# A change to a kernel

A Trainium2 kernel in Tile. Each change is traced through the code before it is run; then its result is given, and at the end why.

## The inputs

From the reference program:

~~~python
D_MODEL = 1024
BATCH = 1
SEQ = 1024
DEPTH = 2
CHUNK = 64
SB_BLOCK = 128
EPS = 1e-6
GLA_HEADS = 4
GLA_HEAD_K = 64
GLA_HEAD_V = 128
GLA_DK = GLA_HEADS * GLA_HEAD_K
GLA_DV = GLA_HEADS * GLA_HEAD_V
GLA_GATE_RANK = 16
GLA_GATE_NORMALIZER = 16.0
SB_HEADS = 8
SB_HEAD_DIM = 64
SB_D = SB_HEADS * SB_HEAD_DIM
MIX_WIDTH = GLA_DV + SB_D
IN_WIDTH = 2 * GLA_DK + 2 * GLA_DV + GLA_GATE_RANK + 3 * SB_D
CONV_WIDTH = 31
D_FF = -(-8 * D_MODEL // (3 * 256)) * 256
N_EVEN = (DEPTH + 1) // 2
N_ODD = DEPTH // 2
kernel_name = "hybrid_gla_stickbreaking_conformer_trunk"
_drawn_inputs = setup_inputs
def setup_inputs(seed: int = 0) -> dict:
    key = jax.random.key(seed)
    ks = iter(jax.random.split(key, 32))
    def nrm(shape, scale):
        return jax.random.normal(next(ks), shape, jnp.float32) * scale
    def gain(shape):
        return 1.0 + nrm(shape, 0.05)
    return {
        "x": nrm((BATCH, SEQ, D_MODEL), 1.0),
        "mix_norm": gain((DEPTH, D_MODEL)),
        "ffn_norm": gain((DEPTH, D_MODEL)),
        "hy_w_in": nrm((N_EVEN, D_MODEL, IN_WIDTH), D_MODEL ** -0.5),
        "hy_w_gate2": nrm((N_EVEN, GLA_GATE_RANK, GLA_DK), GLA_GATE_RANK ** -0.5),
        "hy_b_gate": nrm((N_EVEN, GLA_DK), 0.1),
        "hy_gla_norm": gain((N_EVEN, GLA_HEAD_V)),
        "hy_sb_q_norm": gain((N_EVEN, SB_HEAD_DIM)),
        "hy_sb_k_norm": gain((N_EVEN, SB_HEAD_DIM)),
        "hy_w_out": nrm((N_EVEN, MIX_WIDTH, D_MODEL), MIX_WIDTH ** -0.5),
        "cv_w_pw1": nrm((N_ODD, D_MODEL, 2 * D_MODEL), D_MODEL ** -0.5),
        "cv_b_pw1": nrm((N_ODD, 2 * D_MODEL), 0.02),
        "cv_w_dw": nrm((N_ODD, CONV_WIDTH, D_MODEL), CONV_WIDTH ** -0.5),
        "cv_b_dw": nrm((N_ODD, D_MODEL), 0.02),
        "cv_ln_g": gain((N_ODD, D_MODEL)),
        "cv_ln_b": nrm((N_ODD, D_MODEL), 0.02),
        "cv_w_pw2": nrm((N_ODD, D_MODEL, D_MODEL), D_MODEL ** -0.5),
        "cv_b_pw2": nrm((N_ODD, D_MODEL), 0.02),
        "ffn_w_gate": nrm((DEPTH, D_MODEL, D_FF), D_MODEL ** -0.5),
        "ffn_w_up": nrm((DEPTH, D_MODEL, D_FF), D_MODEL ** -0.5),
        "ffn_w_down": nrm((DEPTH, D_FF, D_MODEL), D_FF ** -0.5),
    }
def setup_inputs(seed=0):
    import zlib
    import numpy as np
    out = dict(_drawn_inputs(seed))
    spreads = {}
    factors = {'hy_b_gate': 2.747,
     'hy_sb_q_norm': 5.062,
     'hy_sb_k_norm': 5.589,
     'cv_b_pw1': 5.86,
     'cv_b_dw': 3.184,
     'cv_ln_b': 6.247,
     'cv_b_pw2': 3.855,
     'hy_gla_norm': 2.747,
     'cv_ln_g': 2.872}
    for name, (base, spread) in spreads.items():
        noise = np.random.default_rng([zlib.crc32(name.encode()), seed]).standard_normal(out[name].shape)
        drawn = base * np.exp(spread * noise) if base else spread * noise
        out[name] = __import__('jax').numpy.asarray(drawn.astype(out[name].dtype))
    for name, factor in factors.items():
        out[name] = (out[name] * factor).astype(out[name].dtype)
    return out
~~~

## The kernel

This version passes the check below. Parts that the changes do not touch are left out, as marked.

~~~python
from contextlib import ExitStack
import concourse.bass as bass
import concourse.tile as tile
from concourse import mybir
from concourse.masks import make_identity
from concourse._compat import with_exitstack
F32 = mybir.dt.float32
F32R = mybir.dt.float32r
I32 = mybir.dt.int32
BF16 = mybir.dt.bfloat16
AF = mybir.ActivationFunctionType
ALU = mybir.AluOpType
DVE = mybir.EngineType.DVE
PSUM = bass.MemoryType.PSUM
DRAM = bass.MemoryType.DRAM
P = 128
D = 1024
T = 1024
NK = D // P
NT = T // P
# ... lines 21 to 27 stand in the diff
LN_EXP_SET = 6
SIGMOID_SET = 2
BACC = dict(dynamic_dma_scratch_size=1024)
def r32(ap):
    return ap.bitcast(F32)
@with_exitstack
def trunk(ctx, tc, x, mix_norm, ffn_norm, hy_w_in, hy_w_gate2, hy_b_gate, hy_gla_norm,
          hy_sb_q_norm, hy_sb_k_norm, hy_w_out, cv_w_pw1, cv_b_pw1, cv_w_dw, cv_b_dw,
          cv_ln_g, cv_ln_b, cv_w_pw2, cv_b_pw2, ffn_w_gate, ffn_w_up, ffn_w_down, out):
# ... lines 37 to 39 left out
    const = ctx.enter_context(tc.tile_pool(name="const", bufs=1))
    hold = ctx.enter_context(tc.tile_pool(name="hold", bufs=1))
    dram = ctx.enter_context(tc.tile_pool(name="dram", bufs=1, space=DRAM))
    ident = const.tile([P, P], F32, name="ident")
    make_identity(nc, ident)
# ... lines 45 to 65 left out
    mixg = [va[:, 8 * l:8 * l + 8] for l in range(2)]
    gq, gk, g_gla, b_gate = va[:, 16:17], va[:, 17:18], va[:, 18:19], va[:, 19:21]
    ffng = [vb[:, 8 * l:8 * l + 8] for l in range(2)]
    b_pw1, b_dw, ln_g, ln_b = vb[:, 16:32], vb[:, 32:40], vb[:, 40:48], vb[:, 48:56]
    def split(hi, lo, src, scale=None, eng=None):
        if scale is None:
            nc.scalar.copy(hi, src)
            (eng or nc.vector).tensor_sub(lo, src, r32(hi))
        else:
            nc.scalar.mul(hi, src, scale)
            nc.vector.scalar_tensor_tensor(lo, src, scale, r32(hi), op0=ALU.mult, op1=ALU.subtract)
    small = ctx.enter_context(tc.tile_pool(name="small", bufs=2))
    weights_es = ctx.enter_context(ExitStack())
    raw_p = weights_es.enter_context(tc.tile_pool(name="raw", bufs=2))
    ws_p = weights_es.enter_context(tc.tile_pool(name="ws", bufs=8))
# ... lines 81 to 88 left out
        for _ in range(3):
# ... lines 90 to 94 left out
    def h_tile(name):
        return hold.tile([P, NK, TH], F32R, name=name, tag="h", bufs=4)
    ACT2, BOTH = [nc.scalar.mul] * 2, [nc.scalar.mul, nc.vector.tensor_scalar_mul]
    def norm_stats(xt, junk, name):
        ss = small.tile([P, 8], F32, name=f"ss_{name}", tag="ss")
        s4 = small.tile([P, 4], F32, name=f"s4_{name}", tag="s4")
        rs = small.tile([P, 4], F32, name=f"rs_{name}", tag="rs")
        for i in range(4):
            for j in range(2):
                nc.scalar.activation(junk[i][j], xt[i][:, 512 * j:512 * j + 512], AF.Square,
                                     accum_out=ss[:, 4 * j + i:4 * j + i + 1])
        nc.vector.tensor_add(s4, ss[:, 0:4], ss[:, 4:8])
        inv_sqrt(rs, s4, 1.0 / D, name)
        return rs
# ... lines 109 to 113 left out
        hi, lo = h_tile(f"hh_{name}"), h_tile(f"hl_{name}")
# ... lines 115 to 120 left out
    def load_cols(w, c0, name, n=256):
        raw = raw_p.tile([P, NK, n], F32, name=f"raw_{name}", tag="raw")
        nc.sync.dma_start(raw, w[:, c0:c0 + n].rearrange("(k p) c -> p k c", p=P))
        return raw
    def load_rows(w, r0, n, j, name):
        raw = raw_p.tile([P, n, 512], F32, name=f"raw_{name}", tag="raw")
        nc.sync.dma_start(raw, w[r0:r0 + P * n, 512 * j:512 * j + 512].rearrange("(k p) c -> p k c", p=P))
        return raw
    def parts(raw_ap, name, shape=(P, NK, P)):
        hi = ws_p.tile(list(shape), F32R, name=f"wh_{name}", tag="ws")
        lo = ws_p.tile(list(shape), F32R, name=f"wl_{name}", tag="ws")
        split(hi, lo, raw_ap, eng=weight_engine[0])
        return hi, lo
    weight_engine = [nc.vector]
    def interleave(main, filler):
        res, done = [], 0
        for i, step in enumerate(main):
            res.append(step)
            n = (len(filler) * (i + 1)) // len(main)
            res += filler[done:n]
            done = n
        return res
    marks = []
    def run(steps):
        ready = [s for s in steps if isinstance(s, tuple)]
        got = {}
        def fetch():
            if ready:
                s = ready.pop(0)
                got[id(s)] = s[0]()
        fetch()
        for s in steps:
            if isinstance(s, tuple):
                w = got.pop(id(s))
                fetch()
                s[1](w)
                marks.append(next(i for i in reversed(nc.cur_bb.bb.instructions) if i.engine == DVE))
            else:
                s()
    def mm3(ps, sh, sl, mh, ml, first, last, **kw):
        nc.tensor.matmul(ps, sh, mh, start=first, stop=False, **kw)
        nc.tensor.matmul(ps, sh, ml, start=False, stop=False, **kw)
        nc.tensor.matmul(ps, sl, mh, start=False, stop=last, **kw)
    def down(w, r0, acts, xt, tiles, ps, tag, j, name):
        n = len(acts)
        def weights():
            raw = load_rows(w, r0, n, j, f"{name}{j}")
            wts = []
            for q in range(0, n, 2):
                m = min(2, n - q)
                hi, lo = parts(raw[:, q:q + m, :], f"{name}{j}{q}", (P, m, 512))
                wts += [(hi[:, e, :], lo[:, e, :]) for e in range(m)]
            return wts
        def body(wts):
            cs = slice(512 * j, 512 * j + 512)
            for i in tiles:
                po = ps.tile([P, 512], F32, name=f"po_{i}_{j}", tag=tag)
                for q in range(n):
                    ah, al = acts[q]()(i)
                    mm3(po, ah, al, *wts[q], q == 0, q == n - 1)
                nc.vector.tensor_add(xt[i][:, cs], xt[i][:, cs], po)
# ... lines 182 to 206 stand in the diff
                            mm3(pm, w[0][:, k, :], w[1][:, k, :], hT()[0][:, k, :], hT()[1][:, k, :],
                                k == 0, k == k0 + 3, skip_group_check=True)
# ... lines 209 to 215 stand in the diff
                prod = pr[1]
            else:
                sigmoid(s, pr[0])
                nc.vector.tensor_mul(s, s, pr[0])
                prod = s
            nc.vector.tensor_mul(prod, s, pr[1])
# ... lines 222 to 237 stand in the diff
                          mybir.DependencyInfo(mybir.DependencyClass.NoSync, mybir.DependencyReason.DATA),
                          reason="activation tables")
    table, users = [], []
    def load_set(set_id):
        ld = nc.scalar.add_instruction(mybir.InstLoadActFuncSet(
            name=nc.get_next_instruction_name(), engine=mybir.EngineType.Activation, act_func_set_id=set_id,
            ins=[], outs=[])).ins
        for i in users + table:
            behind(ld, i)
        users.clear()
        table[:] = [ld]
    def act_in_set(*a, **k):
        i = nc.scalar.activation(*a, **k).ins
        for ld in table:
            behind(i, ld)
        users.append(i)
# ... lines 254 to 256 left out
    dr = lambda name, shape: dram.tile(shape, F32, name=name)
    sr_d = dr("sr_d", [4, P, T])
    gq_d = dr("gq_d", [P, 2, T])
    ke_d = dr("ke_d", [P, 2, T])
    gv_d = dr("gv_d", [T, 512])
    q_d = dr("q_d", [4, P, T])
# ... lines 263 to 269 stand in the diff
            t = x_tile(f"xr{i}")[:, 0:D]
            nc.sync.dma_start(t, xin[i * P:(i + 1) * P, :])
            xres[i] = t
    def out_project(h, ps, ft):
        oT = []
        def load(g):
            if not oT:
                oT.extend((h_tile(f"oTh{h}"), h_tile(f"oTl{h}")))
            for c in range(4 * g, 4 * g + 4):
                o = ft(f"ot{c}{h}")
                nc.sync.dma_start(o, o_d[c, :, TH * h:TH * h + TH])
                split(oT[0][:, c, :], oT[1][:, c, :], o)
        res = []
        for g in (1, 0):
            acts = [lambda c=c: lambda i: (oT[0][:, c, sub(i)], oT[1][:, c, sub(i)]) for c in range(4 * g, 4 * g + 4)]
            res.append(lambda g=g: load(g))
            res += [down(hy_w_out[0], 512 * g, acts, xres, range(4 * h, 4 * h + 4), ps, "b", j, f"wo{g}{h}")
                    for j in range(2)]
        return res
    with ExitStack() as es:
        ftp = es.enter_context(tc.tile_pool(name="ft1", bufs=5))
        tp = es.enter_context(tc.tile_pool(name="t1", bufs=8))
        bcp = es.enter_context(tc.tile_pool(name="bc1", bufs=6))
        wtp = es.enter_context(tc.tile_pool(name="wt1", bufs=2))
        gp = es.enter_context(tc.tile_pool(name="g1", bufs=1))
        psp = es.enter_context(tc.tile_pool(name="ps1", bufs=1, space=PSUM))
        class Ps:
            BUFS = {"a": 2, "b": 2, "zw": 3, "o": 1}
            def tile(self, shape, dt, name, tag):
                return psp.tile(shape, dt, name=name, tag=tag, bufs=self.BUFS[tag])
        ps = Ps()
        psum = lambda tag, name: ps.tile([P, 512], F32, name, tag)
        ft = lambda name: ftp.tile([P, 512], F32, name=name, tag="ft")
# ... lines 303 to 334 left out
        hT = []
# ... lines 336 to 341 left out
            def weights():
                raw = load_cols(w_in, c0, f"{name}{h}")
                return [parts(raw[:, :, P * c:P * c + P], f"{name}{h}{c}") for c in range(2)]
            def body(ws):
                for c, w in enumerate(ws):
                    pm = psum("a", f"pm_{name}_{c}{h}")
                    for k in range(NK):
                        mm3(pm, w[0][:, k, :], w[1][:, k, :], hT[h][0][:, k, :], hT[h][1][:, k, :],
                            k == 0, k == NK - 1)
                    consume(c, pm)
# ... lines 352 to 410 left out
            def weights():
                raw = load_cols(w_in, 512 + 256 * c, f"gv{c}{h}")
                return [parts(raw[:, 4 * kk:4 * kk + 4, :], f"gv{c}{h}{kk}", (P, 4, 256)) for kk in range(2)]
            def body(ws):
                for i in range(4 * h, 4 * h + 4):
                    pm = psum("a", f"pm_gv{c}{i}")[:, 0:256]
                    hh, hl = hT[i // 4]
                    for k in range(NK):
                        wh, wl = ws[k // 4]
                        mm3(pm, hh[:, k, sub(i)], hl[:, k, sub(i)], wh[:, k % 4, :], wl[:, k % 4, :],
                            k == 0, k == NK - 1)
                    vt = ft(f"gv_{c}{i}")[:, 0:256]
                    nc.scalar.copy(vt, pm)
                    nc.sync.dma_start(gv_d[P * i:P * i + P, 256 * c:256 * c + 256], vt)
# ... lines 425 to 596 left out
        def gla_tile(i):
# ... lines 598 to 618 left out
            for n in range(2):
                pu = psum(gt[n], f"pu{i}{n}")
                rw = slice(64 * n, 64 * n + 64)
                for c in range(2):
                    cs = slice(256 * c, 256 * c + 256)
                    ks = slice(P * c, P * c + P)
# ... lines 625 to 632 left out
            on = gp.tile([P, 512], F32, name=f"on{i}", tag="on", bufs=4)
            gla_o[i] = on
            for c in range(2):
                po = psum(gt[2], f"pgo{i}{c}")
# ... lines 637 to 644 left out
        def gla_out(i):
            on = gla_o[i]
            tk = slice(P * i, P * i + P)
            ss = gp.tile([P, 4], F32, name=f"gss{i}", tag="gss", bufs=2)
# ... lines 649 to 652 left out
            rs = gp.tile([P, 4], F32, name=f"grs{i}", tag="grs", bufs=2)
            inv_sqrt(rs, ss, 1.0 / P, f"g{i}")
            nc.vector.tensor_mul(on.rearrange("p (h v) -> p h v", h=4), on.rearrange("p (h v) -> p h v", h=4),
                                 rs.unsqueeze(2).to_broadcast([P, 4, P]))
            sr = t_tile(f"ssr{i}")
            nc.sync.dma_start(sr.rearrange("p (c t) -> p c t", c=4), sr_d[:, :, tk].rearrange("c p t -> p c t"))
            pt = psum("zw", f"pot{i}")
            for hd in range(4):
                nc.tensor.transpose(pt[:, P * hd:P * hd + P], on[:, P * hd:P * hd + P], ident)
            nc.vector.scalar_tensor_tensor(sr, pt, g_gla, sr, op0=ALU.mult, op1=ALU.mult)
# ... lines 663 to 669 left out
        def ffn_in():
            xn = [x_tile(f"xn_f0{i}") for i in range(4)]
            xn = [[t[:, 0:512], t[:, 512:D]] for t in xn]
            hf.extend(norm_half(xres[0:4], xn, norm_stats(xres[0:4], xn, "f00"), ffng[0], ps, ["b"], "f00",
                                BOTH))
        hf = []
        act = lambda name: x_tile(name, F32R)[:, 0:T]
        def first(f):
            def run_first():
                with tc.high_priority(2000):
                    f()
            return run_first
# ... lines 682 to 688 stand in the diff
        lx0, lxa = (lambda: load_x(0)), (lambda: xa.append(load_xa(1)))
        norm1 = lambda: input_norm(1, input_stats(1))
        q, k, v, gv, r = [[[f(p2, h) for h in range(2)] for p2 in range(2)]
                          for f in (sb_q, lambda p2, h: sb_k(p2, h), sb_v, gla_v, gate_r)]
# ... lines 693 to 698 left out
        first_mul = list(last_mul)
        run([q[0][0], lxa, load_columns, k[0][0], norm1, q[1][0], k[1][0], (gate_weights, gla_gate), v[0][0],
             use_sigmoid] + a0[:2] + [v[1][0]] + a0[2:4] + [gkk[0]] + a0[4:6] + [gqq[0]] + a0[6:8] + [gv[0][0]]
            + a0[8:10] + [gv[1][0]] + g0[:1] + a0[10:12] + [r[0][0]] + g0[1:2] + a0[12:14] + [r[1][0]] + g0[2:3]
# ... lines 703 to 722 stand in the diff
        u_pairs = lambda name: [[u_tile(f"{name}{i}{j}")[:, 0:512] for j in range(2)] for i in range(4)]
        def norm(h, gcol, name):
# ... lines 725 to 732 stand in the diff
            nc.sync.dma_start(wr[0:TAPS, :], cv_w_dw[0, :, 512 * hh:512 * hh + 512])
            pw = ps.tile([P, 512], F32, name=f"pwd{hh}", tag="n")
            for k in range(4):
                nc.tensor.transpose(pw[:, 32 * k:32 * k + TAPS], wr[0:TAPS, P * k:P * k + P], ident[0:TAPS, 0:TAPS])
            nc.vector.tensor_copy(wd[:, 4 * hh:4 * hh + 4, 0:TAPS],
                                  pw[:, 0:P].rearrange("p (k j) -> p k j", j=32)[:, :, 0:TAPS])
        halo = cp.tile([P, NK, TAPS - 1], F32, name="halo")
        us = {}
        def pw1_steps(h, hT):
            raws = {}
            def weights(c):
                if c % 2 == 0:
                    for t in range(2):
                        raws[t] = load_cols(cv_w_pw1[0], D * t + P * c, f"p{c}{t}{h}")
                return [parts(raws[t][:, :, P * (c % 2):P * (c % 2) + P], f"p{c}{t}{h}") for t in range(2)]
            def chunk(c, ws):
                u = u_tile(f"u{c}{h}")
# ... lines 750 to 755 left out
                for t, w in enumerate(ws):
                    pm = ps.tile([P, 512], F32, name=f"pp{c}{h}{t}", tag="a")
                    for k in range(NK):
                        mm3(pm, w[0][:, k, :], w[1][:, k, :], hT()[0][:, k, :], hT()[1][:, k, :], k == 0, k == NK - 1)
                    pr.append(pm)
                sg = ft(f"sg{c}{h}")
                nc.scalar.activation(sg, pr[1], AF.Sigmoid, bias=b_pw1[:, NK + c:NK + c + 1])
                nc.vector.scalar_tensor_tensor(u[:, TAPS - 1:], pr[0], b_pw1[:, c:c + 1], sg,
                                               op0=ALU.add, op1=ALU.mult)
                if h == 0:
                    nc.gpsimd.tensor_copy(halo[:, c, :], u[:, TH:TH + TAPS - 1])
            return [(lambda c=c: weights(c), lambda ws, c=c: chunk(c, ws)) for c in range(NK)]
        cT, sums = {}, {}
        def conv_steps(h, chunks, on_pool=()):
            def piece(c, j0, j1):
                u = us[h, c]
                if j0 == 0:
                    cT[h, c] = cvp.tile([P, TH], F32, name=f"cv{h}{c}", tag="cv")
                    sums[h, c] = cT[h, c] if c in on_pool else ps.tile([P, TH], F32, name=f"cs{h}{c}", tag="cv")
                acc = sums[h, c]
                for j in range(j0, j1):
                    tap, w = u[:, j:j + TH], wd[:, c, j:j + 1]
# ... lines 778 to 781 left out
                            m = cvp.tile([P, TH], F32, name=f"tap{h}{c}{j}", tag="tap", bufs=2)
# ... lines 783 to 793 left out
        def layer_norm(h, res):
            xn = {}
            def stats(i):
# ... lines 797 to 800 left out
                mv, rs, nb = lv[:, 0:2], lv[:, 2:3], lv[:, 3:4]
                pl = []
                for j in range(2):
                    pt = ps.tile([P, 512], F32, name=f"plt{h}{i}{j}", tag="n")
                    for k in range(4):
                        nc.tensor.transpose(pt[:, sub(k)], cT[h, 4 * j + k][:, sub(i)], ident)
                    nc.vector.bn_stats(bst[:, j, :], pt)
                    pl.append(pt)
                nc.vector.bn_aggr(mv, bst)
                inv_sqrt(rs, mv[:, 1:2], 1.0, f"l{h}{i}")
                nc.vector.scalar_tensor_tensor(nb, mv[:, 0:1], -1.0, rs, op0=ALU.mult, op1=ALU.mult)
                for j in range(2):
                    nc.scalar.activation(xn[i][j], pl[j], AF.Identity, scale=rs, bias=nb)
            def swish(k):
                if k == 0:
                    res.extend((h_tile(f"sh{h}"), h_tile(f"sl{h}")))
                pt = ps.tile([P, 512], F32, name=f"pls{h}{k}", tag="n")
                for i in range(4):
                    nc.tensor.transpose(pt[:, sub(i)], xn[i][k // 4][:, sub(k)], ident)
                s = ft(f"ls{h}{k}")
                nc.scalar.activation(s, pt, AF.Silu, scale=ln_g[:, k:k + 1], bias=ln_b[:, k:k + 1])
                split(res[0][:, k, :], res[1][:, k, :], s)
            return [lambda i=i: stats(i) for i in range(4)] + [lambda k=k: swish(k) for k in range(NK)]
        def pw2(h, sT):
            res = []
            for g in range(2):
                acts = [lambda k=k: lambda i: (sT[0][:, k, sub(i)], sT[1][:, k, sub(i)])
                        for k in range(4 * g, 4 * g + 4)]
                res += [down(cv_w_pw2[0], 512 * g, acts, xres, range(4 * h, 4 * h + 4), ps, "b", j, f"q{g}{h}")
                        for j in range(2)]
            return res
        def add_bias(h):
            bb = act(f"bb{h}").bitcast(F32)
# ... lines 834 to 1002 stand in the diff
_INS = ['x', 'mix_norm', 'ffn_norm', 'hy_w_in', 'hy_w_gate2', 'hy_b_gate', 'hy_gla_norm', 'hy_sb_q_norm',
        'hy_sb_k_norm', 'hy_w_out', 'cv_w_pw1', 'cv_b_pw1', 'cv_w_dw', 'cv_b_dw', 'cv_ln_g', 'cv_ln_b',
        'cv_w_pw2', 'cv_b_pw2', 'ffn_w_gate', 'ffn_w_up', 'ffn_w_down']
def kernel(**inputs):
# ... lines 1007 to 1011 left out
    for name in _INS:
        a = _np.ascontiguousarray(inputs[name])
        arrays[f"in_{name}_dram"] = a
        args.append(nc.dram_tensor(f"in_{name}_dram", a.shape, mybir.dt.from_np(a.dtype), kind="ExternalInput").ap())
    args.append(nc.dram_tensor("out_0_dram", (1, T, D), F32, kind="ExternalOutput").ap())
# ... lines 1017 to 1020 left out
~~~

## The check

Each version is built for the chip and then run in the instruction-level simulator with its race detector on. The run must end, and the outputs must be finite and agree with the reference within bounds. A version can fail by a data race, a semaphore race, a deadlock, NaN or inf, wrong values, a read of memory that it has not written, or a refusal by the build. The simulator fills memory that was never written with NaN and refuses most reads of bytes that still belong to an earlier tile. Tile gives a tile its slot at its first write; tiles of one tag take their slots in the order in which the code first writes them, while other ready work may be reordered; a deadlock over slots is found when the kernel is built.

## Change 1, to the kernel above

~~~diff
--- before.py
+++ after.py
@@ -21,7 +21,7 @@
 TH = T // 2
 DFF = 2816
 NF = DFF // P
-NP = NF // 2
+NPS = (7, NF // 2)
 EPS = 1e-6
 TAPS = 31
 MASKED = -1e30
@@ -182,25 +182,27 @@
         return weights, body
     def sub(i):
         return slice(P * (i % 4), P * (i % 4) + P)
-    def ffn_steps(l, h, hT, xt, ps, ft, act, use_silu, group, last=NF, early=None):
+    def ffn_steps(l, h, hT, xt, ps, ft, act, use_silu, groups, keep=None):
         raws, acts = {}, {}
+        order = [f for g in groups for f in g]
         def weights(f):
-            if f % 2 == 0:
-                n = P * min(2, last - f)
-                raws["g"] = load_cols(ffn_w_gate[l], P * f, f"g{l}{f}{h}", n)
-                raws["u"] = load_cols(ffn_w_up[l], P * f, f"u{l}{f}{h}", n)
-            c0 = P * (f % 2)
-            return [parts(raws[t][:, :, c0:c0 + P], f"{t}{l}_{f}_{h}") for t in ("g", "u")]
+            if f not in raws:
+                n = 2 if f + 1 in order else 1
+                pair = {t: load_cols(w[l], P * f, f"{t}{l}{f}{h}", n * P) for t, w in (("g", ffn_w_gate), ("u", ffn_w_up))}
+                for c in range(n):
+                    raws[f + c] = {t: pair[t][:, :, P * c:P * c + P] for t in pair}
+            return [parts(raws[f][t], f"{t}{l}_{f}_{h}") for t in ("g", "u")]
         def chunk(f, ws):
             nm = f"{l}_{f}_{h}"
+            kept = keep is not None and f < NPS[l]
             pr = []
             for t, w in zip(("g", "u"), ws):
                 pr.append(ps.tile([P, 512], F32, name=f"p{t}{nm}", tag="a"))
-                if early is None:
+                if not kept:
                     for k in range(NK):
                         mm3(pr[-1], w[0][:, k, :], w[1][:, k, :], hT()[0][:, k, :], hT()[1][:, k, :],
                             k == 0, k == NK - 1)
-            if early is not None:
+            if kept:
                 for k0 in (0, 4):
                     for t, (pm, w) in enumerate(zip(pr, ws)):
                         for k in range(k0, k0 + 4):
@@ -209,7 +211,7 @@
                         if k0 == 0:
                             m1 = ft(f"m{t}{nm}")
                             nc.scalar.copy(m1, pm)
-                            nc.sync.dma_start(early[t, f], m1)
+                            nc.sync.dma_start(keep[t, f], m1)
             s = ft(f"s{nm}")
             if use_silu:
                 nc.scalar.activation(s, pr[0], AF.Silu)
@@ -222,16 +224,14 @@
             at = act(f"a{nm}")
             split(at[:, 0:TH], at[:, TH:T], prod)
             acts[f] = lambda i: (at[:, sub(i)], at[:, TH + P * (i % 4):TH + P * (i % 4) + P])
-        steps, late, f = [], [], 0
-        while f < last:
-            n = min(group, last - f)
-            for c in range(f, f + n):
+        steps, late = [], []
+        for g in groups:
+            for q, c in enumerate(g):
                 steps.append((lambda c=c: weights(c), lambda ws, c=c: chunk(c, ws)))
-                if c == f + 1:
+                if q == min(1, len(g) - 1):
                     steps += late
-            late = [down(ffn_w_down[l], P * f, [lambda c=c: acts[c] for c in range(f, f + n)], xt,
-                         range(4 * h, 4 * h + 4), ps, "b", j, f"d{l}_{f}_{h}") for j in range(2)]
-            f += n
+            late = [down(ffn_w_down[l], P * g[0], [lambda c=c: acts[c] for c in g], xt,
+                         range(4 * h, 4 * h + 4), ps, "b", j, f"d{l}_{g[0]}_{h}") for j in range(2)]
         return steps + late
     def behind(later, earlier):
         tc.add_manual_dep(later, earlier.name,
@@ -263,7 +263,7 @@
     k_d = dr("k_d", [4, P, T])
     v_d = dr("v_d", [4, P, NT, P])
     o_d = dr("o_d", [8, P, T])
-    m1_d = dr("m1_d", [2, NP, P, TH])
+    m1_d = [dr(f"m1_d{l}", [2, NPS[l], P, TH]) for l in range(2)]
     xres = [None] * NT
     def load_x(h):
         for i in range(4 * h, 4 * h + 4):
@@ -682,7 +682,8 @@
         a0, a1, g0, g1, o0, o1 = [[first(s) for s in f(h)] for f in (sb_steps, gla_steps, gla_out_steps)
                                   for h in range(2)]
         w0 = out_project(0, ps, lambda name: bcp.tile([P, T], F32, name=name, tag="bc")[:, 0:512])
-        f0 = ffn_steps(0, 0, lambda: hf, xres, ps, ft, act, False, 2)
+        f0 = ffn_steps(0, 0, lambda: hf, xres, ps, ft, act, False,
+                       [[0, 1], [2, 3], [4, 5], [6], [14, 15], [16, 17], [18]], m1_d[0])
         input_norm(0, input_stats(0))
         use_ln_exp = lambda: load_set(LN_EXP_SET)
         use_sigmoid = lambda: load_set(SIGMOID_SET)
@@ -703,20 +704,186 @@
             + a0[14:] + [q[0][1]] + g0[3:] + [v[0][1]] + o0[:2] + [q[1][1]] + o0[2:] + [v[1][1], gkk[1], lx0]
             + w0[0:1] + [gqq[1]] + w0[1:3] + [use_ln_exp, k[0][1], k[1][1], use_sigmoid] + w0[3:4] + [gv[0][1]]
             + w0[4:] + [gv[1][1], r[0][1], r[1][1]]
-            + a1[:2] + [ffn_in] + interleave(f0[:-12], interleave(a1[2:], g1 + o1)) + f0[-12:])
+            + a1[:2] + [ffn_in] + interleave(f0[:-4], interleave(a1[2:], g1 + o1)) + f0[-4:])
     cvp = ctx.enter_context(tc.tile_pool(name="cv2", bufs=8))
+    def psum_pools(es, name, banks):
+        pools = {t: es.enter_context(tc.tile_pool(name=f"{name}{t}", bufs=n, space=PSUM)) for t, n in banks}
+        class Ps:
+            def tile(self, shape, dt, name, tag):
+                return pools[tag].tile(shape, dt, name=name, tag=tag)
+        return Ps()
+    def token_sums(l, hi_lo, ps, tags, ft, tiles, t3=None):
+        hi_lo = [hi_lo, (h_tile(f"hh_f{l}1"), h_tile(f"hl_f{l}1"))]
+        b11, b21, b12, b22 = [[[m[:, k, :] for k in ks] for m in hl] for hl in hi_lo for ks in (range(4), range(4, 8))]
+        t2 = [[cvp.tile([P, TH], F32R, name=f"t2_{l}{m}{k}", tag="cv") for k in range(4)] for m in range(2)]
+        xt, gcol = xres[4:8], ffng[l]
+        xn = [[tiles[2 * i + j] for j in range(2)] for i in range(4)]
+        rs = norm_stats(xt, xn, f"f{l}1")
+        for j in range(2):
+            for i in range(4):
+                BOTH[i % 2](xn[i][j], xt[i][:, 512 * j:512 * j + 512], rs[:, i:i + 1])
+        for k in range(4):
+            pt = []
+            for kk in (k, k + 4):
+                pt.append(ps.tile([P, 512], F32, name=f"pt_f{l}1_{kk}", tag=tags[k % 2]))
+                for i in range(4):
+                    nc.tensor.transpose(pt[-1][:, sub(i)], xn[i][kk // 4][:, sub(kk)], ident)
+            g1, g2 = gcol[:, k:k + 1], gcol[:, k + 4:k + 5]
+            r2, r3 = ft(f"r2_{l}{k}"), ft(f"r3_{l}{k}")
+            r1 = cvp.tile([P, TH], F32, name=f"r1_{l}{k}", tag="tap", bufs=2)
+            sub1 = lambda out, in0, g, in1: nc.vector.scalar_tensor_tensor(out, in0, g, in1, op0=ALU.mult, op1=ALU.subtract)
+            nc.scalar.mul(r2, pt[1], g2)
+            nc.scalar.mul(b22[0][k], pt[1], g2)
+            sub1(r3, pt[0], g1, r2)
+            if t3 is not None:
+                split(b12[0][k], b12[1][k], pt[0], g1)
+            sub1(pt[0], pt[0], g1, r32(b11[0][k]))
+            nc.vector.tensor_sub(r1, pt[0], r32(b11[1][k]))
+            sub1(r2, pt[1], g2, r1)
+            split(t2[0][k], t2[1][k], r2, eng=nc.gpsimd)
+            sub1(b22[1][k], pt[1], g2, r32(b22[0][k]))
+            for t, r in ((t3 or b12, r3), (b11, r1)):
+                split(t[0][k], t[1][k], r, eng=nc.gpsimd)
+        return (b11, t2, t3 or b12, b21, b22), hi_lo[1]
+    def five_products(l, blocks, es, order):
+        NP = NPS[l]
+        pools = {}
+        for nm, bufs in order:
+            pools[nm] = es.enter_context(tc.tile_pool(name=f"{nm}3{l}", bufs=bufs))
+        ap3, sp3, fp3, wp3 = [pools[nm] for nm in ("act", "s", "ft", "w")]
+        ps = psum_pools(es, f"ps3{l}", (("b", 2), ("a", 6)))
+        ft = lambda name: fp3.tile([P, 512], F32, name=name, tag="ft")
+        s_tile = lambda name: sp3.tile([P, 512], F32, name=name, tag="s")
+        act = lambda name: ap3.tile([P, T], F32R, name=name, tag="a")
+        k1, k2 = slice(0, 4), slice(4, 8)
+        t1, t2, t3, t4, b22 = blocks
+        before_t4 = marks[-2]
+        def token_sum4(k):
+            r = ft(f"t4_{l}{k}")
+            i = nc.vector.tensor_add(r, r32(t4[0][k]), r32(t4[1][k]))
+            behind(i.ins, before_t4)
+            nc.vector.tensor_sub(r, r, r32(t2[0][k]))
+            nc.vector.tensor_sub(r, r, r32(t2[1][k]))
+            split(t4[0][k], t4[1][k], r, eng=nc.gpsimd)
+        def product(pm, w, b, first=True, alone=False):
+            for k in range(4):
+                mm3(pm, w[0][:, k, :], w[1][:, k, :], b[0][k], b[1][k], first and k == 0, k == 3,
+                    skip_group_check=not alone)
+        def pair_weights(w, t, f):
+            nm = f"{'gu'[t]}{l}{f}"
+            raw = raw_p.tile([P, 2, NK, P], F32, name=f"raw_{nm}", tag="raw")
+            for e in range(2):
+                c0 = P * (NP * e + f)
+                nc.sync.dma_start(raw[:, e], w[:, c0:c0 + P].rearrange("(k p) c -> p k c", p=P))
+            a1, a2 = raw[:, 0], raw[:, 1]
+            u = ft(f"m{nm}")
+            nc.sync.dma_start(u, m1_d[l][t, f])
+            s1 = wp3.tile([P, 4, P], F32, name=f"s1{nm}", tag="w")
+            nc.vector.tensor_add(s1, a2[:, k1, :], a2[:, k2, :])
+            nc.vector.tensor_sub(a2[:, k1, :], a2[:, k1, :], a1[:, k1, :])
+            nc.vector.tensor_sub(a1[:, k1, :], s1, a1[:, k1, :])
+            nc.vector.tensor_sub(a1[:, k2, :], a1[:, k2, :], a1[:, k1, :])
+            s24, s3a = parts(a1, f"s24{nm}"), parts(a2, f"s3a{nm}")
+            ws1 = ws_p.tile([P, NK, P], F32R, name=f"ws1{nm}", tag="ws")
+            split(ws1[:, k1, :], ws1[:, k2, :], s1)
+            part = lambda w, k: (w[0][:, k, :], w[1][:, k, :])
+            return u, part(s24, k1), part(s3a, k1), (ws1[:, k1, :], ws1[:, k2, :]), part(s24, k2), part(s3a, k2)
+        def pair_products(ws, nm, done):
+            u, s2, s3, s1, s4, a22 = ws
+            pm = lambda i: ps.tile([P, 512], F32, name=f"ps{i}{nm}", tag="a")
+            p1, p3, p2 = pm(1), pm(3), pm(2)
+            product(p1, s2, t2, alone=True)
+            product(p3, s1, t1)
+            nc.vector.tensor_add(u, u, p1)
+            v = ft(f"v{nm}")
+            nc.vector.tensor_add(v, u, p3)
+            product(p2, s3, t3)
+            done(1, 1, p2, v)
+            product(p3, s4, b22, first=False)
+            done(0, 1, p3, u)
+            product(p2, a22, t4, first=False)
+            done(1, 0, p2, u)
+        at = {}
+        def pair_steps(f):
+            s = {}
+            def gate(ws):
+                def done(i, j, pm, add):
+                    s[i, j] = s_tile(f"s{f}{i}{j}")
+                    nc.vector.tensor_add(s[i, j], add, pm)
+                    nc.scalar.activation(s[i, j], s[i, j], AF.Silu)
+                pair_products(ws, f"g{l}{f}", done)
+            def up(ws):
+                def done(i, j, pm, add):
+                    c = ft(f"c{f}{i}{j}")
+                    nc.vector.tensor_add(c, add, pm)
+                    nc.vector.tensor_mul(s[i, j], s[i, j], c)
+                    at[NP * i + f, j] = act(f"ap{f}{i}{j}")
+                    split(at[NP * i + f, j][:, 0:TH], at[NP * i + f, j][:, TH:T], s[i, j])
+                pair_products(ws, f"u{l}{f}", done)
+            return [(lambda: pair_weights(ffn_w_gate[l], 0, f), gate), (lambda: pair_weights(ffn_w_up[l], 1, f), up)]
+        down_parts = {}
+        def pair_down(f, js, halves):
+            def weights():
+                if (f, 0) not in down_parts:
+                    raw = raw_p.tile([P, 2, D], F32, name=f"raw_dp{l}{f}", tag="raw")
+                    for e in range(2):
+                        nc.sync.dma_start(raw[:, e, :], ffn_w_down[l][P * (NP * e + f):P * (NP * e + f + 1), :])
+                    down_parts[f, 0] = raw
+                    down_parts[f, 1] = {}
+                raw, got = down_parts[f, 0], down_parts[f, 1]
+                for j in js:
+                    if j not in got:
+                        got[j] = parts(raw[:, :, 512 * j:512 * j + 512], f"dp{l}{f}{j}", (P, 2, 512))
+                return got
+            def body(got):
+                for j in js:
+                    cs = slice(512 * j, 512 * j + 512)
+                    for i in [4 * h + q for h in halves for q in range(4)]:
+                        po = ps.tile([P, 512], F32, name=f"po_{i}_{j}", tag="b")
+                        chunks = (0, 1) if i >= 4 else (1,)
+                        for e in chunks:
+                            a = at[NP * e + f, i // 4]
+                            mm3(po, a[:, sub(i)], a[:, TH + P * (i % 4):TH + P * (i % 4) + P], got[j][0][:, e, :],
+                                got[j][1][:, e, :], e == chunks[0], e == 1)
+                        nc.vector.tensor_add(xres[i][:, cs], xres[i][:, cs], po)
+            return weights, body
+        steps, late = [lambda k=k: token_sum4(k) for k in range(4)], []
+        for f in range(NP):
+            mats = pair_steps(f)
+            steps += mats[:1] + late + mats[1:]
+            if l == 0 and f == NP - 1:
+                late = [pair_down(f, (0, 1), (h,)) for h in range(2)]
+            else:
+                late = [pair_down(f, (j,), (0, 1)) for j in range(2)]
+        return steps, late
+    hT = {}
+    with ExitStack() as mid:
+        weight_engine[0] = nc.vector
+        tp3 = mid.enter_context(tc.tile_pool(name="t3", bufs=1))
+        t3 = tp3.tile([P, 2, 4, TH], F32R, name="t3")
+        with ExitStack() as es:
+            ap = es.enter_context(tc.tile_pool(name="act0", bufs=3))
+            ftp = es.enter_context(tc.tile_pool(name="ft0", bufs=3))
+            xp = es.enter_context(tc.tile_pool(name="xn0", bufs=8))
+            ps = psum_pools(es, "ps0", (("b", 2), ("a", 4), ("n", 2)))
+            ft = lambda name: ftp.tile([P, 512], F32, name=name, tag="ft")
+            act = lambda name: ap.tile([P, T], F32R, name=name, tag="a")
+            f0 = ffn_steps(0, 0, lambda: hf, xres, ps, ft, act, True, [[19, 20, 21]])
+            load_x(1)
+            run(f0[:2] + out_project(1, ps, ft) + f0[2:3])
+            xn = [xp.tile([P, 512], F32, name=f"xn_f01{i}", tag="x") for i in range(8)]
+            blocks, hT["f01"] = token_sums(0, hf, ps, ("n", "a"), ft, xn, [[t3[:, m, k, :] for k in range(4)] for m in range(2)])
+            run(f0[3:])
+        with ExitStack() as es:
+            steps, late = five_products(0, blocks, es, (("act", 4), ("s", 4), ("ft", 6), ("w", 2)))
+            run(steps + late)
     with ExitStack() as es:
         weight_engine[0] = nc.gpsimd
+        up = es.enter_context(tc.tile_pool(name="u2", bufs=11))
         ftp = es.enter_context(tc.tile_pool(name="ft2", bufs=3))
-        ap = es.enter_context(tc.tile_pool(name="act2", bufs=7))
-        up = es.enter_context(tc.tile_pool(name="u2", bufs=10))
+        ap = es.enter_context(tc.tile_pool(name="act2", bufs=6))
         cp = es.enter_context(tc.tile_pool(name="c2", bufs=1))
-        psp2 = es.enter_context(tc.tile_pool(name="ps2", bufs=1, space=PSUM))
-        class Ps2:
-            BUFS = {"a": 3, "b": 2, "n": 2, "cv": 1}
-            def tile(self, shape, dt, name, tag):
-                return psp2.tile(shape, dt, name=name, tag=tag, bufs=self.BUFS[tag])
-        ps = Ps2()
+        ps = psum_pools(es, "ps2", (("b", 2), ("a", 3), ("cv", 1), ("n", 2)))
         ft = lambda name: ftp.tile([P, 512], F32, name=name, tag="ft")
         act = lambda name: ap.tile([P, T], F32R, name=name, tag="a")
         u_tile = lambda name: up.tile([P, TAPS - 1 + TH], F32, name=name, tag="u")
@@ -725,8 +892,6 @@
             xn = u_pairs(f"xn_{name}")
             xt = xres[4 * h:4 * h + 4]
             return norm_half(xt, xn, norm_stats(xt, xn, name), gcol, ps, ["n"], name, ACT2)
-        load_x(1)
-        run(out_project(1, ps, ft))
         wd = cp.tile([P, NK, 32], F32, name="wd")
         for hh in range(2):
             wr = ft(f"wdrow{hh}")
@@ -834,169 +999,30 @@
             nc.sync.dma_start(bb, cv_b_pw2[0].partition_broadcast(P))
             for i in range(4 * h, 4 * h + 4):
                 nc.gpsimd.tensor_add(xres[i], xres[i], bb)
-        hT = {}
         def norm_step(h, gcol, name):
             return lambda: hT.update({name: norm(h, gcol, name)})
         p0 = pw1_steps(0, lambda: hT["c0"])
         p1 = pw1_steps(1, lambda: hT["c1"])
         s0, s1 = [], []
         ln0, ln1 = layer_norm(0, s0), layer_norm(1, s1)
-        f01 = ffn_steps(0, 1, lambda: hT["f01"], xres, ps, ft, act, True, 4)
-        f10 = ffn_steps(1, 0, lambda: hT["f10"], xres, ps, ft, act, True, 4, NP, m1_d)
-        c0 = conv_steps(0, range(NK))
+        f01 = ffn_steps(0, 1, lambda: hT["f01"], xres, ps, ft, act, True, [[14, 15, 16, 17], [18, 19, 20, 21]])
+        f10 = ffn_steps(1, 0, lambda: hT["f10"], xres, ps, ft, act, True,
+                        [[0, 1, 2], [3, 4], [5, 6, 7], [8, 9, 10]], m1_d[1])
+        c0 = interleave(conv_steps(0, (0, 2, 3, 5, 6, 7)), conv_steps(0, (1, 4), (1, 4)))
         c1 = [interleave(conv_steps(1, cs), conv_steps(1, (q,), (q,))) for cs, q in (((0, 2), 1), ((3, 5, 6, 7), 4))]
-        block = lambda hi, lo, ks: ([hi[:, k, :] for k in ks], [lo[:, k, :] for k in ks])
-        blocks, raw_t1 = {}, []
-        def token_sums():
-            hha, hla = hT["f10"]
-            hhb, hlb = h_tile("hh_f11"), h_tile("hl_f11")
-            t2 = [[cvp.tile([P, TH], F32R, name=f"t2_{m}{k}", tag="cv") for k in range(4)] for m in range(2)]
-            for nm, hi, lo in (("1", hha, hla), ("2", hhb, hlb)):
-                blocks["1" + nm], blocks["2" + nm] = [block(hi, lo, ks) for ks in (range(4), range(4, 8))]
-            blocks["t2"] = t2
-            xt, xn, gcol = xres[4:8], u_pairs("xn_f11"), ffng[1]
-            rs = norm_stats(xt, xn, "f11")
-            for j in range(2):
-                for i in range(4):
-                    nc.scalar.mul(xn[i][j], xt[i][:, 512 * j:512 * j + 512], rs[:, i:i + 1])
-            for k in range(4):
-                pt = []
-                for kk in (k, k + 4):
-                    pt.append(ps.tile([P, 512], F32, name=f"pt_f11_{kk}", tag="n"))
-                    for i in range(4):
-                        nc.tensor.transpose(pt[-1][:, sub(i)], xn[i][kk // 4][:, sub(kk)], ident)
-                g1, g2 = gcol[:, k:k + 1], gcol[:, k + 4:k + 5]
-                r2, r3 = ft(f"r2_{k}"), ft(f"r3_{k}")
-                if k < 2:
-                    r1 = cvp.tile([P, TH], F32, name=f"r1_{k}", tag="tap", bufs=2)
-                else:
-                    r1 = u_tile(f"r1_{k}")[:, 0:TH]
-                raw_t1.append(r1)
-                b11, b12, b22 = [[m[k] for m in blocks[b]] for b in ("11", "12", "22")]
-                nc.scalar.mul(r2, pt[1], g2)
-                nc.scalar.mul(b22[0], pt[1], g2)
-                nc.vector.scalar_tensor_tensor(r3, pt[0], g1, r2, op0=ALU.mult, op1=ALU.subtract)
-                nc.vector.scalar_tensor_tensor(pt[0], pt[0], g1, r32(b11[0]), op0=ALU.mult, op1=ALU.subtract)
-                nc.vector.tensor_sub(r1, pt[0], r32(b11[1]))
-                nc.vector.scalar_tensor_tensor(r2, pt[1], g2, r1, op0=ALU.mult, op1=ALU.subtract)
-                split(t2[0][k], t2[1][k], r2, eng=nc.gpsimd)
-                nc.vector.scalar_tensor_tensor(b22[1], pt[1], g2, r32(b22[0]), op0=ALU.mult, op1=ALU.subtract)
-                split(b12[0], b12[1], r3, eng=nc.gpsimd)
-        def token_sum1():
-            for k in range(4):
-                split(blocks["11"][0][k], blocks["11"][1][k], raw_t1[k], eng=nc.gpsimd)
         q0 = pw2(0, s0)
-        run([norm_step(0, mixg[1], "c0"), lambda: add_bias(0)] + p0[:2] + [norm_step(1, ffng[0], "f01")]
-            + interleave(p0[2:] + f01[:25], c0) + interleave(f01[25:31], ln0) + f01[31:]
+        run([norm_step(0, mixg[1], "c0"), lambda: add_bias(0)] + f01[:1] + p0[:2]
+            + interleave(p0[2:] + f01[1:9], c0) + interleave(f01[9:], ln0)
             + [norm_step(1, mixg[1], "c1"), lambda: add_bias(1)] + q0[:2] + p1[:2]
             + interleave(p1[2:4] + q0[2:], c1[0])
-            + [norm_step(0, ffng[1], "f10")] + interleave(p1[4:] + f10[:9], c1[1])
-            + interleave(f10[9:12] + f10[14:15], ln1) + pw2(1, s1) + [token_sums] + f10[12:14] + [token_sum1] + f10[15:])
+            + [norm_step(0, ffng[1], "f10")] + interleave(p1[4:] + f10[:12], c1[1])
+            + interleave(f10[12:14] + f10[16:17], ln1) + pw2(1, s1))
+        xn = [t for pair in u_pairs("xn_f11") for t in pair]
+        blocks, _ = token_sums(1, hT["f10"], ps, ("n", "a"), ft, xn)
+        run(f10[14:16] + f10[17:])
     with ExitStack() as es:
         weight_engine[0] = nc.vector
-        ap3 = es.enter_context(tc.tile_pool(name="act3", bufs=6))
-        sp3 = es.enter_context(tc.tile_pool(name="s3", bufs=4))
-        fp3 = es.enter_context(tc.tile_pool(name="ft3", bufs=6))
-        wp3 = es.enter_context(tc.tile_pool(name="w3", bufs=2))
-        psp3 = es.enter_context(tc.tile_pool(name="ps3", bufs=1, space=PSUM))
-        class Ps3:
-            BUFS = {"a": 6, "b": 2}
-            def tile(self, shape, dt, name, tag):
-                return psp3.tile(shape, dt, name=name, tag=tag, bufs=self.BUFS[tag])
-        ps = Ps3()
-        ft = lambda name: fp3.tile([P, 512], F32, name=name, tag="ft")
-        s_tile = lambda name: sp3.tile([P, 512], F32, name=name, tag="s")
-        act = lambda name: ap3.tile([P, T], F32R, name=name, tag="a")
-        k1, k2 = slice(0, 4), slice(4, 8)
-        t1, t2, t3, t4, b22 = [blocks[b] for b in ("11", "t2", "12", "21", "22")]
-        before_t4 = marks[-2]
-        def token_sum4(k):
-            r = ft(f"t4_{k}")
-            i = nc.vector.tensor_add(r, r32(t4[0][k]), r32(t4[1][k]))
-            behind(i.ins, before_t4)
-            nc.vector.tensor_sub(r, r, r32(t2[0][k]))
-            nc.vector.tensor_sub(r, r, r32(t2[1][k]))
-            split(t4[0][k], t4[1][k], r, eng=nc.gpsimd)
-        def product(pm, w, b, first=True, alone=False):
-            for k in range(4):
-                mm3(pm, w[0][:, k, :], w[1][:, k, :], b[0][k], b[1][k], first and k == 0, k == 3,
-                    skip_group_check=not alone)
-        def pair_weights(w, t, f):
-            nm = f"{'gu'[t]}{f}"
-            raw = raw_p.tile([P, 2, NK, P], F32, name=f"raw_{nm}", tag="raw")
-            for e in range(2):
-                c0 = P * (NP * e + f)
-                nc.sync.dma_start(raw[:, e], w[:, c0:c0 + P].rearrange("(k p) c -> p k c", p=P))
-            a1, a2 = raw[:, 0], raw[:, 1]
-            u = ft(f"m{nm}")
-            nc.sync.dma_start(u, m1_d[t, f])
-            s1 = wp3.tile([P, 4, P], F32, name=f"s1{nm}", tag="w")
-            nc.vector.tensor_add(s1, a2[:, k1, :], a2[:, k2, :])
-            nc.vector.tensor_sub(a2[:, k1, :], a2[:, k1, :], a1[:, k1, :])
-            nc.vector.tensor_sub(a1[:, k1, :], s1, a1[:, k1, :])
-            nc.vector.tensor_sub(a1[:, k2, :], a1[:, k2, :], a1[:, k1, :])
-            s24, s3a = parts(a1, f"s24{nm}"), parts(a2, f"s3a{nm}")
-            ws1 = ws_p.tile([P, NK, P], F32R, name=f"ws1{nm}", tag="ws")
-            split(ws1[:, k1, :], ws1[:, k2, :], s1)
-            part = lambda w, k: (w[0][:, k, :], w[1][:, k, :])
-            return u, part(s24, k1), part(s3a, k1), (ws1[:, k1, :], ws1[:, k2, :]), part(s24, k2), part(s3a, k2)
-        def pair_products(ws, nm, done):
-            u, s2, s3, s1, s4, a22 = ws
-            pm = lambda i: ps.tile([P, 512], F32, name=f"ps{i}{nm}", tag="a")
-            p1, p3, p2 = pm(1), pm(3), pm(2)
-            product(p1, s2, t2, alone=True)
-            product(p3, s1, t1)
-            nc.vector.tensor_add(u, u, p1)
-            v = ft(f"v{nm}")
-            nc.vector.tensor_add(v, u, p3)
-            product(p2, s3, t3)
-            done(1, 1, p2, v)
-            product(p3, s4, b22, first=False)
-            done(0, 1, p3, u)
-            product(p2, a22, t4, first=False)
-            done(1, 0, p2, u)
-        at = {}
-        def pair_steps(l, f):
-            s = {}
-            def gate(ws):
-                def done(i, j, pm, add):
-                    s[i, j] = s_tile(f"s{f}{i}{j}")
-                    nc.vector.tensor_add(s[i, j], add, pm)
-                    nc.scalar.activation(s[i, j], s[i, j], AF.Silu)
-                pair_products(ws, f"g{f}", done)
-            def up(ws):
-                def done(i, j, pm, add):
-                    c = ft(f"c{f}{i}{j}")
-                    nc.vector.tensor_add(c, add, pm)
-                    nc.vector.tensor_mul(s[i, j], s[i, j], c)
-                    at[NP * i + f, j] = act(f"ap{f}{i}{j}")
-                    split(at[NP * i + f, j][:, 0:TH], at[NP * i + f, j][:, TH:T], s[i, j])
-                pair_products(ws, f"u{f}", done)
-            return [(lambda: pair_weights(ffn_w_gate[l], 0, f), gate), (lambda: pair_weights(ffn_w_up[l], 1, f), up)]
-        raw_d = {}
-        def pair_down(l, f, j):
-            def weights():
-                if j == 0:
-                    raw_d[f] = raw_p.tile([P, 2, D], F32, name=f"raw_dp{f}", tag="raw")
-                    for e in range(2):
-                        nc.sync.dma_start(raw_d[f][:, e, :], ffn_w_down[l][P * (NP * e + f):P * (NP * e + f + 1), :])
-                return parts(raw_d[f][:, :, 512 * j:512 * j + 512], f"dp{f}{j}", (P, 2, 512))
-            def body(ws):
-                cs = slice(512 * j, 512 * j + 512)
-                for i in range(NT):
-                    po = ps.tile([P, 512], F32, name=f"po_{i}_{j}", tag="b")
-                    chunks = (0, 1) if i >= 4 else (1,)
-                    for e in chunks:
-                        a = at[NP * e + f, i // 4]
-                        mm3(po, a[:, sub(i)], a[:, TH + P * (i % 4):TH + P * (i % 4) + P], ws[0][:, e, :], ws[1][:, e, :],
-                            e == chunks[0], e == 1)
-                    nc.vector.tensor_add(xres[i][:, cs], xres[i][:, cs], po)
-            return weights, body
-        steps, late = [lambda k=k: token_sum4(k) for k in range(4)], []
-        for f in range(NP):
-            mats = pair_steps(1, f)
-            steps += mats[:1] + late + mats[1:]
-            late = [pair_down(1, f, j) for j in range(2)]
+        steps, late = five_products(1, blocks, es, (("act", 6), ("s", 4), ("ft", 10), ("w", 2)))
         store = lambda j: [nc.sync.dma_start(xout[i * P:(i + 1) * P, 512 * j:512 * j + 512],
                                              xres[i][:, 512 * j:512 * j + 512]) for i in range(NT)]
         run(steps + [late[0], lambda: store(0), late[1], lambda: store(1)])
~~~

### Trace

1. Hunks, in order.
- `NP` becomes `NPS = (7, 11)`.
- `ffn_steps` takes explicit `groups` and `keep`; tags "raw", "ws", PSUM "a".
- `keep[t, f]` replaces `early`; `late` follows the second chunk of each group, or the only one.
- `m1_d` becomes two DRAM tiles, `[2, 7, P, TH]` and `[2, 11, P, TH]`.
- Phase-1 `f0` covers chunks 0-6 and 14-18; the tail cut goes from -12 to -4.
- New `psum_pools`, `token_sums`, `five_products`, and a middle phase (pools t3, act0, ft0, xn0, ps0, then act30, s30, ft30, w30, ps30).
- Phase 2: u2 10→11, act2 7→6; `load_x(1)` and `out_project(1)` move up; new `f01`, `f10`, `c0` and step order.
- Last phase: `five_products(1, ...)`, ft 6→10.

2. Coverage of the 22 chunks in layer 0. Half 0: plain 0-6 and 14-18 in phase 1, 19-21 in the middle phase, 7-13 from `done(1, 0, ...)`. Half 1: 0-6 from `done(0, 1)`, 7-13 from `done(1, 1)`, 14-21 from `f01`. In `pair_down`, `chunks = (0, 1) if i >= 4 else (1,)` adds chunk f only to half 1. Each chunk is added once per half. Layer 1: `f10` covers 0-10, pairs give the rest.

3. `weights(f)`. f=0 loads 0,1; f=6: 7 is not in `order`, n=1; f=14 loads 14,15; f=18 n=1. Middle: 19 loads 19,20; 21 alone. `f10`: 0/1, 2/3, 4/5, 6/7, 8/9, 10. Pair 2/3 straddles groups [0,1,2] and [3,4]. The list is c0,c1,c2,c3,c4,d,d: no down load falls between c2 and c3, since `late` follows q=1. In phase 1, [6] gives c6,d,d and then c14,c15; the raw g and u of a pair are released by the parts of the second chunk, written before the next down load. In the middle phase, `f0[:2]` is c19,c20, so both raw slots free before the `out_project` weights.

4. `keep`. Writes: `kept` for f<7 fills `m1_d[0][t, 0..6]`; reads in `pair_weights` cover f in range(7). For l=1 both are 0..10. The middle `f0` and `f01` have `keep=None`. M1 = a1[k1]·B11 from `hf` before it is overwritten.

5. Algebra of `token_sums`. r3 = B12−B22, r1 = B12−B11, r2 = B22−r1. `split(b12..., pt[0], g1)` is traced before `sub1(pt[0], pt[0], ...)` overwrites `pt[0]`, and Tile orders that write after the read. With `t3` given, b12 and b22 stay whole, so `hi_lo[1]` is the true normalised half 1, which `hT["f01"]` needs. b11 and b21 of `hf` are overwritten; the last reader of `hf` is c21 (`f0[2:3]`), traced before. `f0[3:]` holds the two downs, which read `acts` and `xres[0:4]` only. Each `sub1` has one PSUM input and writes fp32, or float32r for `b22[1]`.

6. Slot "tap", bufs 2. Layer 0: r1 is consumed by `split(b11...)` inside trip k; b11's readers c19-c21 need no tap slot. Layer 1: `f10` is c0,c1,c2,c3,c4,d,d,c5,c6,d,d,c7,c8,c9,d,d,c10,d,d (indices 0-18). `f10[:12]`, `[12:14]` and `[16:17]` run all chunks before `token_sums`; `[14:16]` and `[17:]` are downs. The overwrite of b11 follows every reader in trace order.

7. act2 with 6 slots. `f01` is c14,c15,c16,c17,c18,c19,d,d,c20,c21,d,d. `bb0` is freed by Pool adds; a14..a19 make 6 live, then the downs free four. `f10`: a0-a4 is 5; a3-a6 is 4; a5-a10 is 6 with both down groups deferred. `add_bias(1)` comes well before. The count is exactly 6 and `token_sums` takes no act tile. act0: a19-a21 in 3 slots. act30 with 4: pair f writes 3 tiles in `up`, after `late` of f−1 has been traced.

8. Tag "h", 4 slots. Middle: `hf` (2) plus oT1 (2); `hh_f01` takes the oT1 slots after the `out_project` downs. Phase 2: `hT["f01"]` lives to c21 (`f01[9]`); c0 takes the slots of `hf`. `ln0` swish needs c0 freed, and p0 is finished by then. c1 follows `f01`; f10 follows q0; s1 follows p1; `hh_f11` follows `pw2(1)`. Never more than four.

9. Tag "cv", 8 slots. t2 of layer 0 fills all 8 and is freed at the end of `five_products(0)`, before conv. `c0` writes 8 `cT` tiles; the pool-side chunks 1 and 4 read `us[0, c]`. Does conv step for chunk c precede p0[c]? The main list `p0[2:] + f01[1:9]` has 14 steps, p0[7] at index 5. Filler is spread evenly, so chunk 7 lands near index 12 and chunk 2 after index 1 or later; chunk 4 starts halfway. The step count per chunk sits in left-out lines. u2: 8 u tiles of half 0 free in conv before `ln0`; 11 slots exceed the earlier 10.

10. ft0 with 3 slots in `token_sums`: r2, r3 per trip, both released by splits of that trip into t2 and t3. PSUM: k even uses "n" (2), k odd "a" (4; 3 in phase 2, with no chunk open). Banks: 2+4+2 = 8, 2+6 = 8, 2+3+1+2 = 8.

11. Last `late` of layer 0: `pair_down(6, (0,1), (0,))` then `(1,)`. The first loads raw and 4 ws tiles; the second finds both j in `got` and reuses them. Prefetch: up weights 5 ws plus 4 is 9 against 8 slots; the ninth waits on `product(p3, s1, t1)`, the last reader of `ws1`, since s24 is also read as s4. The fetch is traced before the `up` body on DVE, but the gate-to-up prefetch already holds 10 tiles in the same way, with other ready work reordered; the up matmuls and their DVE adds do not depend on the waiting split.

12. `late` for l=1 keeps the per-j form, so `store(0)` follows `late[0]`. The j=1 parts come from raw held since j=0; only the next up weights take the second raw slot.

13. `xres[0:4]` is normed for "c0" after all layer-0 adds; `norm_step(1, mixg[1])` follows `f01[9:]`, which includes the final downs. `add_bias(0)` follows the c0 norm, and no layer-0 down touches half 0 afterwards.

14. SBUF per partition in KiB, phase pools on top of cv2. Old phase 2: ft 6 + act 28 + u 10×2168 B ≈ 21.2, giving 55.2 plus c2. New: 6 + 24 + 23.3 = 53.3 plus c2. Middle, inner: t3 16 + 12 + 6 + 16 = 50. Pairs, layer 0: 16 + 16 + 8 + 12 + 4 = 56. Last: 24 + 8 + 20 + 4 = 56. c2 holds wd 1024 B and halo 960 B, so old phase 2 was about 57.1; 56 lies below it.

15. Activation sets. The middle `f0` uses Silu without `load_set`; `inv_sqrt` and `sigmoid` are left out. `behind(i.ins, marks[-2])` points at an earlier DVE instruction of a down step, which does not depend on t4.

16. Weighing. No printed line yields a certain fault. Possible ones, in order: a slot deadlock at exact counts (act2 at 6, ws at 9 against 8), then pool placement at build. The riskiest new access is the in-place overwrite of `hf` in `token_sums(0, ...)`, closed by `run(f0[:2] + out_project(1, ps, ft) + f0[2:3])`, which traces every reader first. The forecast is a pass.

Verdict before the run: it passes the check (chance of passing: 66 in 100).

### Result

The version deadlocked.

~~~text
DeadlockException: Deadlock detected!
Tile raw_p000_10623 (needed by I-10624, InstDMACopy from kernel.py::123) is waiting for a slot of tag 'raw' of pool 'raw' (bufs=2); all of that tag's slots are held by raw_g0141_10504, raw_u0141_10506.
If the tiles on a line above must be live at the same time, raise bufs= for their tag or give some of them another tag.
  line 1043, in kernel: with tile.TileContext(nc, schedule_with_timeline_sim=True) as tc:
~~~

## Trying a fix

`raw_p000` is the first load of `p0[0]`. The two slots of 'raw' hold `raw_g0141` and `raw_u0141`, which `f01[:1]` loads for chunks 14 and 15. Their last reader is the `parts` of chunk 15, `f01[1]`. The new order `f01[:1] + p0[:2]` puts the pw1 loads before it, so neither slot frees. Running `f01[:2]` first closes the pair and keeps `f01` work ahead of `p0`. The same slip sits in `f10`: `weights` pairs 4/5 and 6/7, but `late` follows the second chunk of a group, so down loads fall between 4 and 5 and between 6 and 7. Pairing only a group's chunk at an odd position with the one before it loads 3/4 and 5/6 together, and 2, 7 and 10 alone. The groups, and so the act counts, stay.

~~~diff
--- before.py
+++ after.py
@@ -185,5 +185,5 @@
     def ffn_steps(l, h, hT, xt, ps, ft, act, use_silu, groups, keep=None):
         raws, acts = {}, {}
-        order = [f for g in groups for f in g]
+        order = [f for g in groups for f in g[1::2]]
         def weights(f):
             if f not in raws:
@@ -1012,6 +1012,6 @@
         c1 = [interleave(conv_steps(1, cs), conv_steps(1, (q,), (q,))) for cs, q in (((0, 2), 1), ((3, 5, 6, 7), 4))]
         q0 = pw2(0, s0)
-        run([norm_step(0, mixg[1], "c0"), lambda: add_bias(0)] + f01[:1] + p0[:2]
-            + interleave(p0[2:] + f01[1:9], c0) + interleave(f01[9:], ln0)
+        run([norm_step(0, mixg[1], "c0"), lambda: add_bias(0)] + f01[:2] + p0[:2]
+            + interleave(p0[2:] + f01[2:9], c0) + interleave(f01[9:], ln0)
             + [norm_step(1, mixg[1], "c1"), lambda: add_bias(1)] + q0[:2] + p1[:2]
             + interleave(p1[2:4] + q0[2:], c1[0])
~~~

Every raw pair is now split by two adjacent chunk steps, with no foreign load between them. Groups of two and four load as before, and so do `[6]`, `[18]` and `[19, 20, 21]`. The list beside `c0` shrinks from 14 to 13 steps, and `p0` still runs ahead of the conv chunks. Act tiles still peak at exactly 6 in both `f01` and `f10`. What remains is a later slot deadlock in tags whose uses are partly left out, or wrong values. Chance of passing: 77 in 100.

The patched version passed the check.

The pass confirms that the two edits together let the build and the check finish; neither was tested alone, so the `f10` slip is not proven by a run, and the patched version was not run on a chip. The patch cures the fault for the check. It gives up the joint loads of 2/3, 4/5 and 6/7: `f10` now makes seven loads per matrix, not six. So "Groups of two and four load as before" does not hold for the group `[3, 4]`: its chunks came with the loads 2/3 and 4/5, and now share one load. Chunk 15 also leaves the stretch interleaved with `c0`.

## Why change 1 failed

The rule comes from the check: tiles of one tag are first written in code order. The raw g and u of one pair fill both slots of 'raw', so a load written between the two steps that share them waits for slots that only the later step releases. The later step cannot go first: its `parts` writes tiles of tag "ws", and those come in code order after the "ws" tiles made from the waiting load.

Before the change, `f % 2` pairing, groups that start at even chunks and `late` after `c == f + 1` kept each pair closed before a down load, and `p0[2:] + f01[:25]` put `f01` after the first pw1 pair.

The build stops here.

On a chip. The build stops while the instructions are being ordered, so no program exists and nothing reaches a chip.

The trace in hindsight. Step 3 checked the raw lifetime for both `f0` lists and, in part, for `f10`, but never for `f01`. Steps 7, 8 and 9 used `f01`, step 9 quoting "`p0[2:] + f01[1:9]`", yet counted other slots. None asked whether chunks 14 and 15 stay neighbours.

Step 3 also closed `f10` early: "no down load falls between c2 and c3". That is true, but step 6's own list has c4,d,d,c5 and c6,d,d,c7, where `load_rows` needs a raw slot inside a pair. By the code that is a second deadlock; no run showed it alone.

Step 16's "No printed line yields a certain fault" was false. The counts it suspected, act2 at 6 and "ws" at 9 against 8, are unchanged in the patched version, which builds.

To carry over. When a change re-slices or regroups step lists in which one load serves two steps, check at every cut and every inserted step that the pair's last reader is written before the first load of the same tag that needs a slot the pair holds.
